# A change to a kernel

A Trainium2 kernel in raw Bass. Each change is traced through the code before it is run; then its result is given, and at the end why.

## The inputs

From the reference program:

~~~python
D_MODEL = 2048
BATCH = 1
SEQ = 256
DEPTH = 2
DEC_BATCH = 1
DEC_SEQ = 512
PAST_LEN = 128
HEAD_DIM = 64
N_HEADS_TOTAL = D_MODEL // HEAD_DIM
H_C = N_HEADS_TOTAL // 4
H_A = (N_HEADS_TOTAL - H_C) // 2
H_B = N_HEADS_TOTAL - H_C - H_A
KV_A = H_A // 4
KV_B = H_B // 4
KV_C = H_C // 4
C_PATTERNS = ((128, 1), (512, 4), (2048, 16))
N_C_GROUPS = len(C_PATTERNS)
D_MIX = (H_A + H_B + H_C) * HEAD_DIM
BLOCK = 128
WIN_A = 128
GRID_W = 64
ROPE_THETA = 10000.0
T5_BUCKETS = 32
T5_MAX_DISTANCE = 1024
N_BIAS_HEADS = H_A + N_C_GROUPS * H_C
RMS_EPS = 1e-6
NEG_INF = -1e30
SPLIT_SIZES = (
    H_A * HEAD_DIM, KV_A * HEAD_DIM, KV_A * HEAD_DIM, H_A * HEAD_DIM,
    H_B * HEAD_DIM, KV_B * HEAD_DIM, KV_B * HEAD_DIM, H_B * HEAD_DIM,
    N_C_GROUPS * H_C * HEAD_DIM, N_C_GROUPS * KV_C * HEAD_DIM, N_C_GROUPS * KV_C * HEAD_DIM, H_C * HEAD_DIM,
)
D_IN_PROJ = sum(SPLIT_SIZES)
kernel_name = "hybrid_parallel_group_encoder"
_drawn_inputs = setup_inputs
def setup_inputs(seed: int = 0) -> dict:
    key = jax.random.key(seed)
    ks = jax.random.split(key, 13)
    f32 = jnp.float32
    return {
        "x_prompt": jax.random.normal(ks[0], (BATCH, SEQ, D_MODEL), f32),
        "x_sample": jax.random.normal(ks[1], (DEC_BATCH, DEC_SEQ, D_MODEL), f32),
        "ln_g": 1.0 + 0.05 * jax.random.normal(ks[2], (DEPTH, D_MODEL), f32),
        "w_in": jax.random.normal(ks[3], (DEPTH, D_MODEL, D_IN_PROJ), f32) * D_MODEL ** -0.5,
        "q_norm_a": 1.0 + 0.05 * jax.random.normal(ks[4], (DEPTH, HEAD_DIM), f32),
        "k_norm_a": 1.0 + 0.05 * jax.random.normal(ks[5], (DEPTH, HEAD_DIM), f32),
        "sink_a": 0.5 * jax.random.normal(ks[6], (DEPTH, H_A), f32),
        "q_norm_b": 1.0 + 0.05 * jax.random.normal(ks[7], (DEPTH, HEAD_DIM), f32),
        "k_norm_b": 1.0 + 0.05 * jax.random.normal(ks[8], (DEPTH, HEAD_DIM), f32),
        "q_norm_c": 1.0 + 0.05 * jax.random.normal(ks[9], (DEPTH, HEAD_DIM), f32),
        "k_norm_c": 1.0 + 0.05 * jax.random.normal(ks[10], (DEPTH, HEAD_DIM), f32),
        "rel_bias": 0.1 * jax.random.normal(ks[11], (T5_BUCKETS, N_BIAS_HEADS), f32),
        "w_out": jax.random.normal(ks[12], (DEPTH, D_MIX, D_MODEL), f32) * D_MIX ** -0.5,
    }
def setup_inputs(seed=0):
    import zlib
    import numpy as np
    out = dict(_drawn_inputs(seed))
    spreads = {}
    factors = {'ln_g': 6.004,
     'q_norm_a': 8.0,
     'k_norm_a': 8.0,
     'sink_a': 8.0,
     'q_norm_b': 8.0,
     'k_norm_b': 8.0,
     'q_norm_c': 8.0,
     'k_norm_c': 8.0,
     'rel_bias': 8.0}
    for name, (base, spread) in spreads.items():
        noise = np.random.default_rng([zlib.crc32(name.encode()), seed]).standard_normal(out[name].shape)
        drawn = base * np.exp(spread * noise) if base else spread * noise
        out[name] = jnp.asarray(drawn.astype(out[name].dtype))
    for name, factor in factors.items():
        out[name] = (out[name] * factor).astype(out[name].dtype)
    return out
~~~

## The kernel

This version passes the check below. Parts that the changes do not touch are left out, as marked.

~~~python
import itertools
import math
from contextlib import ExitStack
import numpy as np
import concourse.bass as bass
from concourse import mybir
F32 = mybir.dt.float32
F32R = mybir.dt.float32r
ALU = mybir.AluOpType
ACT = mybir.ActivationFunctionType
AX_X = mybir.AxisListType.X
P = 128
# ... lines 13 to 15 left out
TOKENS = sum(SEQS)
TT = TOKENS // P
SEQ_TILES = ((0, 2), (2, 6))
DH = 64
H_A, H_B, H_C = 12, 12, 8
KV_A, KV_B, KV_C = 3, 3, 2
# ... lines 22 to 33 left out
UNITS = [(kind, mixer) for kind, mixer, n in UNIT_RUNS for _ in range(n)]
E = len(UNITS) * DH
KC = D // P
SLAB = 512
UPS = SLAB // DH
GATE_TILES = sum(kind == "g" for kind, _ in UNITS) * DH // P
NS_IN = (E - GATE_TILES * P) // SLAB
NS_OUT = D // SLAB
NS = NS_IN + NS_OUT
CHUNKS_IN = NS_IN * KC
KPC = SLAB // P
GATE_CHUNKS = KC // KPC
# ... lines 46 to 49 left out
HALF = TOKENS // 2
# ... lines 51 to 54 left out
SLAB_UNITS = [some(U_QA, 8), some(U_QA + 8, 4) + some(U_KA, 3) + [U_KC], some(U_QB, 8), some(U_QB + 8, 4) + some(U_KB, 3) + [U_KC + 1],
# ... lines 56 to 61 left out
    at = {}
# ... lines 63 to 70 left out
PLACE, BLOCKS, VHEADS = index_units()
# ... lines 72 to 75 left out
        kind, mixer = UNITS[unit]
# ... lines 77 to 94 left out
HEAD_RUNS = [[r for r in RUNS[s] if r[0] in "qk"] for s in range(NS_IN)]
# ... lines 96 to 106 left out
SLAB_BLOCKS = [sum(r[3] for r in HEAD_RUNS[s]) for s in range(NS_IN)]
MAX_BLOCKS = max(SLAB_BLOCKS)
TABLE_W = (1, 1, 0, 0, 0, 0)
TABLE_REACH = [(WIN_A, 1, 1), (C_PATTERNS[0][0] // 2, 1, 1)] + [
    (w // 2, hi - lo, d) for w, d in C_PATTERNS[1:] for lo, hi in SEQ_TILES]
TABLE_COLS = [(2 * w + 1) * P for w in TABLE_W]
ROW_LEN = [c + P - 1 for c in TABLE_COLS]
ROW_AT = [sum(ROW_LEN[:i]) for i in range(len(TABLE_W))]
# ... lines 115 to 125 left out
    for kind, (radius, step, dilation) in enumerate(TABLE_REACH):
        tokens = ((TABLE_W[kind] + 1) * P - 1 - np.arange(ROW_LEN[kind])) * step
        seen = (np.abs(tokens) <= radius) & (tokens % dilation == 0)
        cols = ROW_AT[kind] + np.arange(ROW_LEN[kind])
# ... lines 130 to 142 left out
        return dict(kind=kind, q=PLACE[q + 4 * j], k=PLACE[k + j], v=PLACE[v + j], j=j, g=g, table=table, reach=reach,
                    bias_head=bias_head, chunk=chunk + 2 * j)
# ... lines 145 to 151 left out
PART = 2 * DH + 4
# ... lines 153 to 156 left out
    items, steps = [], []
    for u, hp, t in order:
# ... lines 159 to 164 left out
        items.append(dict(u=u, unit=unit, kind=unit["kind"], hp=hp, t=t, step=len(steps) - 1))
    return items, steps
ITEMS, STEPS = attention_items()
N_ITEMS, N_STEPS = len(ITEMS), len(STEPS)
# ... lines 169 to 171 left out
N_PAIRS = sum(x["kind"] in "ABC" for x in ITEMS)
N_QUADS = sum(x["kind"] == "Q" for x in ITEMS)
N_MERGES = sum(x["kind"] == "C" for x in ITEMS)
# ... lines 175 to 180 left out
BIAS_SETS = [(u, hp) for u, x in enumerate(ATT_UNITS) if x["kind"] != "B" for hp in ((None,) if x["kind"] == "Q" else (0, 1))]
BIAS_NO = {x: i for i, x in enumerate(BIAS_SETS)}
BIAS_LAST = [max(i for i, st in enumerate(STEPS) if (st["u"], st["hp"]) == x) for x in BIAS_SETS]
# ... lines 184 to 186 left out
P_SLOTS = 4
# ... lines 188 to 190 left out
Q_SLOTS = 4
KV_SLOTS = 2
PART_SLOTS = 8
PART_IN_SLOTS = 3
STAT_SLOTS = 8
# ... lines 196 to 204 stand in the diff
X_LAG = 7
# ... lines 206 to 213 left out
DVE_COPIES = np.cumsum([features_first(x) or not on_act(i) for i, x in enumerate(STEPS)]).tolist()
NORMED = np.cumsum([features_first(x) for x in STEPS]).tolist()
SECTION = [max(j for j in range(i + 1) if j == 0 or features_first(STEPS[j]) != features_first(STEPS[j - 1])) for i in range(N_STEPS)]
# ... lines 217 to 228 stand in the diff
NORM_LEAD = 2
SQUARE_SLOTS = [2, 5, 8, 11]
NORM_EARLY = KC - KC // NS_OUT
PER_LOAD = 2
# ... lines 233 to 251 left out
NORM_TILES = TT // 2
# ... lines 253 to 257 left out
        for slot in sorted(POST):
# ... lines 259 to 273 left out
TAIL = 16
N_LOOP = N_STEPS + TAIL
# ... lines 276 to 287 left out
def turn_of_piece(n):
    return next(i for i, done in enumerate(PIECES_BY) if done >= n)
# ... lines 290 to 292 left out
def at_turns(turns):
    table = {}
    for what, turn in turns:
        table.setdefault(min(turn, N_LOOP - 1), []).append(what)
# ... lines 297 to 305 stand in the diff
assert all(PRODUCT_TURN[n] < min(i for i, x in GATE_DRAIN_AT.items() if (n + GATE_SLOTS, 0) in x) for n in range(GATE_TILES - GATE_SLOTS))
# ... lines 307 to 313 stand in the diff
GATE_LOADS_AT = at_items((m, SPLIT_TURN[PER_LOAD * (m - W_RAW) + PER_LOAD - 1] + 1 if PER_LOAD * (m - W_RAW) + PER_LOAD - 1 >= LEAD else 0)
                         for m in range(W_RAW, CHUNKS_GATE // PER_LOAD + W_RAW))
MIX_STORES_AT = at_items((n, PRODUCT_TURN[n] + 2) for n in range(GATE_TILES))
# ... lines 317 to 323 stand in the diff
        def dram(name, shape):
            return nc.dram_tensor(name, shape, F32, kind="Internal").ap()
        def sem(name):
            return ctx.enter_context(nc.semaphore(name))
        heads_t = dram("heads_t", [TT, P, BLOCKS * P])
# ... lines 329 to 334 left out
        top = [nc.sbuf_base]
        def sb(name, shape, dtype=F32):
            size = 4 * int(np.prod(shape[1:]))
            at = (top[0] + 31) // 32 * 32
            top[0] = at + size
            return nc.alloc_sbuf_tensor_at(name, shape, dtype, offset=at)
# ... lines 341 to 343 left out
        after = top[0]
        top[0] = first + 4 * TOKENS * (KC // 2)
# ... lines 346 to 348 left out
        top[0] = first + 4 * TOKENS * (KC + KC // 2)
        rows_sb = sb("rows_sb", [N_BIAS, ROWS_ALL])
        assert top[0] <= after
        top[0] = after
# ... lines 353 to 355 left out
        minus_one = sb("minus_one", [P, 2])
# ... lines 357 to 359 left out
        rstd_row = sb("rstd_row", [P, TOKENS])
# ... lines 361 to 368 left out
        top[0] = tables
        mix = sb("mix", [P, 2, P])
        part_sum = sb("part_sum", [P, 2, 2, P])
        merge_min = sb("merge_min", [P, PART_IN_SLOTS, 2])
        merge_w = sb("merge_w", [P, PART_IN_SLOTS, 3, 2])
        merge_d = sb("merge_d", [P, PART_IN_SLOTS, 3, 2])
        minus_max = sb("minus_max", [P, STAT_SLOTS, 2])
        denom = sb("denom", [P, STAT_SLOTS, 2])
        assert top[0] <= work, (top[0], work)
        top[0] = work
# ... lines 379 to 381 left out
        top[0] = work
# ... lines 383 to 389 left out
        ends.append(top[0])
        top[0] = work
        part_out = sb("part_out", [P, PART_SLOTS, 2, PART])
# ... lines 393 to 399 stand in the diff
        v_t = sb("v_t", [P, KV_SLOTS, TT, DH])
        v_split = sb("v_split", [P, TT, 2 * DH], F32R)
        prob = sb("prob", [P, P_SLOTS, P_COLS])
        pt_at = top[0]
# ... lines 404 to 409 stand in the diff
        gate_t = sb("gate_t", [P, GATE_SLOTS, TOKENS])
        late = max(top[0], ends[0])
        top[0] = late
        ln_rows = sb("ln_rows", [DEPTH * KC, P])
        top[0] = late
# ... lines 415 to 418 left out
        top[0] = late
# ... lines 420 to 422 left out
        bank = [ctx.enter_context(nc.psum_tensor(f"bank{i}", [P, SLAB], F32)) for i in range(8)]
# ... lines 424 to 427 left out
        o_bank = bank[4:6]
        mix_bank = bank[5]
        gate_bank = bank[6:8]
# ... lines 431 to 470 left out
        q_loaded = [sem(f"q_loaded{i}") for i in range(Q_SLOTS)]
        rstd_row_loaded = sem("rstd_row_loaded")
# ... lines 473 to 478 stand in the diff
        mix_stored = [sem(f"mix_stored{i}") for i in range(MIX_SLOTS)]
        mix_back = [sem(f"mix_back{i}") for i in range(BACK_SLOTS)]
# ... lines 481 to 484 left out
        part_loaded = [sem(f"part_loaded{i}") for i in range(PART_IN_SLOTS)]
        part_stored = [sem(f"part_stored{i}") for i in range(PART_SLOTS)]
        scored = sem("scored")
        biased = sem("biased")
        sunk = sem("sunk")
        exped = sem("exped")
# ... lines 491 to 495 left out
        merge_mins = sem("merge_mins")
# ... lines 497 to 502 stand in the diff
        v_lo_done = sem("v_lo_done")
        folded = sem("folded")
        mixed = sem("mixed")
        mix_turned = sem("mix_turned")
        x_stored = sem("x_stored")
        def prob_copied(eng, l, i):
            if features_first(STEPS[i]) or not on_act(i):
                eng.wait_ge(pt_dve, l * DVE_COPIES[-1] + DVE_COPIES[i])
            else:
                eng.wait_ge(pt_act, l * ACT_COPIES[-1] + ACT_COPIES[i])
# ... lines 513 to 530 left out
        def x_slab(l, s, last):
            cols = slice(s * SLAB, (s + 1) * SLAB)
# ... lines 533 to 583 left out
        def ends_merge(i):
            return 0 <= i < N_STEPS and STEPS[i]["last"] and STEPS[i]["kind"] == "C"
# ... lines 586 to 612 left out
            w = STEPS[i]["tiles"] * P
# ... lines 614 to 620 left out
            src = pt_bank[(l * N_STEPS + i) % PT_BANKS][:, 0:st["tiles"] * P].rearrange("p (j n) -> p j n", n=P)
            return src, parts[:, a % 2, 0:st["tiles"], st["r"], :]
# ... lines 623 to 627 left out
        def _(sp):
# ... lines 629 to 643 left out
            def store_values(l, s, t):
                sp.wait_ge(acc_copied, (l * NS_IN + s) * TT + t + 1)
                for u, n in V_RUNS[s]:
                    v0 = PLACE[SLAB_UNITS[s][u]]
                    sp.dma_start(v_rows[t * P:(t + 1) * P, v0 * DH:(v0 + n) * DH],
                                 raw[:, t, u * DH:(u + n) * DH]).then_inc(v_stored, 16)
# ... lines 650 to 662 left out
            def load_unit(l, u):
                unit = ATT_UNITS[u]
                slot, _ = kv_place(l, u)
                if u >= KV_SLOTS:
                    sp.wait_ge(pv_done, l * N_STEPS + UNIT_LAST[u - KV_SLOTS] + 1)
                elif l > 0:
                    sp.wait_ge(pv_done, l * N_STEPS)
                for part in range(2):
                    src = heads_t[:, part * DH:(part + 1) * DH, unit["k"] * P:(unit["k"] + 1) * P].rearrange("t p n -> p t n")
                    for to in range(2):
                        sp.dma_start(k_t[to * DH:(to + 1) * DH, slot, :, part, :].bitcast(F32), src)\
                            .then_inc(kv_loaded[slot], 16)
                if unit["kind"] == "Q":
                    sp.wait_ge(v_stored, 16 * (l * V_STORES + V_BEFORE_LAST))
                sp.dma_start(v_t[:, slot, :, :],
                             v_rows[:, unit["v"] * DH:(unit["v"] + 1) * DH].rearrange("(t p) n -> p t n", p=P))\
                    .then_inc(kv_loaded[slot], 16)
            def load_bias(l, b):
                u, hp = BIAS_SETS[b]
                unit = ATT_UNITS[u]
                if b >= 2:
                    sp.wait_ge(biased, l * N_STEPS + BIAS_LAST[b - 2] + 1)
                kind = unit["table"]
                w = TABLE_COLS[kind]
                for h in range(4 if hp is None else 2):
                    row = (unit["bias_head"] + (h if hp is None else 2 * hp + h)) * ROWS_ALL + ROW_AT[kind]
                    if unit["kind"] == "Q":
                        dst = bias[b % 2][:, 2 * h * w:2 * (h + 1) * w].rearrange("p (s c) -> p s c", s=2)
                        src = bass.AP(bias_rows.tensor, row, [[1, P], [ROW_LEN[kind], 2], [1, w]])
                    else:
                        dst = bias[b % 2][:, h * w:(h + 1) * w]
                        src = bass.AP(bias_rows.tensor, row, [[1, P], [1, w]])
                    sp.dma_start(dst, src).then_inc(bias_loaded[b % 2], 16)
# ... lines 696 to 714 stand in the diff
                at = l * KC + n
                sp.wait_ge(gated, at + 1)
                sp.dma_start(mix_rows[n], mixed_t[:, at % MIX_SLOTS, :]).then_inc(mix_stored[at % MIX_SLOTS], 16)
            def load_back(l, n):
                at = l * KC + n
                sp.wait_ge(mix_stored[at % MIX_SLOTS], 16 * (at // MIX_SLOTS + 1))
                if n < BACK_SLOTS:
                    sp.wait_ge(biased, l * N_STEPS + BIAS_LAST[-1] + 1)
                else:
                    sp.wait_ge(back_lo, at - BACK_SLOTS + 1)
                sp.dma_start(back[:, at % BACK_SLOTS, :], mix_rows[n]).then_inc(mix_back[at % BACK_SLOTS], 16)
            def store_part(l, it):
# ... lines 727 to 732 left out
                dst = bass.AP(part_rows.tensor, first * row + ((unit["g"] - 1) * KV_C + unit["j"]) * 2 * PART,
# ... lines 734 to 756 left out
            for l in range(DEPTH):
# ... lines 758 to 770 left out
                for slot in range(CHUNKS_IN + 1):
                    if slot % PER_LOAD == 0 and slot < CHUNKS_IN:
                        load_weights(l, slot // PER_LOAD + W_RAW)
                    if slot == KC:
# ... lines 775 to 793 stand in the diff
                        load_unit(l, u)
                    for b in BIASES_AT.get(it, ()):
                        load_bias(l, b)
                    for i in PARTS_AT.get(it, ()):
# ... lines 798 to 807 stand in the diff
                sp.wait_ge(x_stored, 16 * l * X_STORES)
                for s in range(NS_OUT):
                    for q in range(KC // PER_LOAD):
                        m = LOADS_OUT + s * (KC // PER_LOAD) + q + W_RAW
                        if m < LOADS:
                            load_weights(l, m)
# ... lines 814 to 820 stand in the diff
                        if q == 3:
# ... lines 822 to 827 left out
        def _(pe):
# ... lines 829 to 841 left out
            def norm_turns(l, k):
                s, j = divmod(k, KC // NS_OUT)
                for g in range(NORM_GROUPS):
                    tiles = (g + 1) * NORM_TILES
# ... lines 846 to 850 left out
                    dst = turn_into(i)
# ... lines 852 to 855 left out
            def head_turns(l, s, t):
# ... lines 857 to 860 left out
                for b in range(0, SLAB_BLOCKS[s], 4):
                    i = TURN_AT[l, s, t, b]
                    dst = turn_into(i)
# ... lines 864 to 866 left out
            def project_chunk(l, c):
# ... lines 868 to 874 left out
                for t in range(TT):
                    if k == 0:
                        if 0 < s < NS_IN:
# ... lines 878 to 883 stand in the diff
                    pe.matmul(acc[t][:], hi, w_hi[:, n % W_RING, :], start=(k == 0), stop=False)
# ... lines 885 to 888 left out
                if k < KC - 1:
# ... lines 890 to 896 stand in the diff
                    pe.wait_ge(w_lo_done, n + 1)
                if k == 0 and l * GATE_TILES + tile > 0:
                    pe.wait_ge(gate_scaled, 2 * (l * GATE_TILES + tile - 1) + h + 1)
                hi, lo = (w[:, n % W_RING, kk * P:(kk + 1) * P] for w in (w_hi, w_lo))
                out, tokens = gate_bank[h][:, 0:HALF], slice(h * HALF, (h + 1) * HALF)
# ... lines 902 to 906 left out
                elif h == 1 and kk == KPC - 1:
                    last.then_inc(gate_used, 1)
# ... lines 909 to 917 stand in the diff
                if i >= S_BANKS:
                    pe.wait_ge(exped if STEPS[i - S_BANKS]["kind"] == "B" else biased, n - S_BANKS + 1)
                keys = k_t[:, kv_place(l, st["u"])[0], :, :, :]
# ... lines 921 to 931 stand in the diff
            def p_turn(l, i):
                st = STEPS[i]
# ... lines 934 to 936 left out
                else:
                    pe.wait_ge(exped, n + 1)
                if i >= PT_BANKS:
                    prob_copied(pe, l, i - PT_BANKS)
                for j in range(st["tiles"]):
# ... lines 942 to 958 left out
                for j in range(st["tiles"]):
# ... lines 960 to 982 left out
                for j in range(st["tiles"]):
                    values = v_split[:, st["a"] + j, :]
                    pe.matmul(out, values, pt_hi[:, a % 2, j, :, :], start=(j == 0), stop=False)
                    last = pe.matmul(out, values, pt_lo[:, a % 2, j, :, :], start=False, stop=(j == st["tiles"] - 1))
# ... lines 987 to 993 left out
            for l in range(DEPTH):
# ... lines 995 to 1013 left out
                pe.wait_ge(acc_copied, (l + 1) * NS_IN * TT)
                for i in range(N_LOOP):
# ... lines 1016 to 1023 left out
                        p_turn(l, i - T_LAG)
                    if 0 <= i - V_LAG < N_STEPS and not features_first(STEPS[i - V_LAG]):
# ... lines 1026 to 1032 stand in the diff
                    if l + 1 < DEPTH and 0 <= k < NORM_EARLY:
                        norm_turns(l + 1, k)
        @block.scalar
        def _(act):
            def split_hi(l, c):
# ... lines 1038 to 1043 left out
                nc.scalar.copy(w_hi[:, n % W_RING, :], w_raw[:, load % W_RAW, j, :]).then_inc(w_hi_done, 1)
# ... lines 1045 to 1103 left out
            def exp_step(l, i):
# ... lines 1105 to 1116 left out
                pair = l * N_PAIRS + ITEMS[st["item"]]["pair_no"]
                cols = st["tiles"] * P + (1 if st["kind"] == "A" else 0)
                dst = src = prob[:, n % P_SLOTS, 0:cols]
# ... lines 1120 to 1128 left out
            def pt_copy(l, i):
                if features_first(STEPS[i]):
                    src, dst = turned_views(act, l, i, pt_hi)
                    nc.scalar.copy(dst, src).then_inc(pt_act, 1)
                elif on_act(i):
                    copy_pt(act, nc.scalar.copy, l, i).then_inc(pt_act, 1)
            def values_hi(l, u):
# ... lines 1136 to 1142 left out
                nc.scalar.copy(v_split[:, :, 0:DH], v_t[:, kv, :, :]).then_inc(v_hi_done, 1)
            def fold_pair(l, i):
                item = ITEMS[STEPS[i]["item"]]
                n, a = l * N_PAIRS + item["pair_no"], item["turned_no"]
                act.wait_ge(pv_done, l * N_STEPS + i + 1)
# ... lines 1148 to 1155 stand in the diff
                v = merge_w[:, m % PART_IN_SLOTS, :, :].rearrange("p g h -> p (g h)")
                nc.scalar.activation(v, v, ACT.Exp).then_inc(merge_exps, 1)
            def mix_copy(l, it):
                item = ITEMS[it]
                m, t = l * N_MERGES + item["merge_no"], item["t"]
                at = l * KC + mixed_chunk(item)
                act.wait_ge(mix_turned, m + 1)
# ... lines 1163 to 1173 stand in the diff
                gate_chunk_used(act, l, (GATE_TILES - 1) * GATE_CHUNKS + n // KPC)
                nc.scalar.copy(act_hi[:, n, :], back[:, at % BACK_SLOTS, :]).then_inc(back_hi, 1)
            for l in range(DEPTH):
# ... lines 1177 to 1203 left out
                for i in range(N_LOOP):
# ... lines 1205 to 1211 left out
                        pt_copy(l, i - T_LAG)
                    if i < N_STEPS:
# ... lines 1214 to 1224 stand in the diff
                    if l + 1 < DEPTH or c + LEAD < CHUNKS_OUT:
                        split_hi(l, OUT0 + c + LEAD)
                    if c + BACK_LEAD < KC:
# ... lines 1228 to 1234 left out
        def _(dve):
# ... lines 1236 to 1372 left out
            def invert(l, i):
                st = STEPS[i]
                pair = l * N_PAIRS + ITEMS[st["item"]]["pair_no"]
# ... lines 1376 to 1378 left out
            def values_lo(l, u):
                kv, _ = kv_place(l, u)
                dve.wait_ge(v_hi_done, l * len(TURNED_UNITS) + TURNED_UNITS.index(u) + 1)
                nc.vector.tensor_tensor(v_split[:, :, DH:2 * DH], v_t[:, kv, :, :], v_split[:, :, 0:DH].bitcast(F32),
                                        ALU.subtract).then_inc(v_lo_done, 1)
            def add_folded(l, i):
# ... lines 1385 to 1387 left out
                dve.wait_ge(folded, l * N_TURNED + a + 1)
# ... lines 1389 to 1392 left out
                    dve.wait_ge(mix_stored[at % MIX_SLOTS], 16 * (at // MIX_SLOTS))
# ... lines 1394 to 1400 stand in the diff
                dve.wait_ge(pv_done, l * N_STEPS + ITEMS[it]["step"] + 1)
                nc.vector.tensor_copy(part_out[:, q % PART_SLOTS, :, 0:2 * DH],
                                      o_bank[0][:, 0:4 * DH].rearrange("p (h n) -> p h n", h=2)).then_inc(part_taken, 1)
            def merge_minima(l, it):
                item = ITEMS[it]
                m, pair = l * N_MERGES + item["merge_no"], l * N_PAIRS + item["pair_no"]
# ... lines 1407 to 1425 stand in the diff
                    cols = slice(r * DH, (r + 1) * DH)
                    ins = nc.vector.scalar_tensor_tensor(
                        out=mix[:, m % 2, cols], in0=o[:, cols], scalar=merge_w[:, m % PART_IN_SLOTS, 2, r:r + 1],
                        in1=part_sum[:, m % 2, 0, cols], op0=ALU.mult, op1=ALU.add)
                ins.then_inc(mixed, 1)
            def scale_gate(l, n, h):
# ... lines 1432 to 1434 left out
                    dve.wait_ge(rstd_row_loaded, 16 * (l + 1))
# ... lines 1436 to 1443 stand in the diff
                nc.vector.tensor_tensor(act_lo[:, n, :], back[:, at % BACK_SLOTS, :], act_hi[:, n, :].bitcast(F32),
                                        ALU.subtract).then_inc(back_lo, 1)
            def add_residual(l, s, t):
                dve.wait_ge(acc_done, (l * NS + NS_IN + s) * TT + t + 1)
# ... lines 1448 to 1450 left out
                nc.vector.tensor_tensor(v, acc[t][:], v, ALU.add).then_inc(acc_added, 1)
            for l in range(DEPTH):
# ... lines 1453 to 1482 left out
                for i in range(N_LOOP):
# ... lines 1484 to 1495 left out
                    if 0 <= i - T_LAG < N_STEPS:
# ... lines 1497 to 1507 stand in the diff
                    if s > 0 and k == 0:
# ... lines 1509 to 1519 left out
        def _(pool):
            nc.gpsimd.memset(half[:], -0.5)
            nc.gpsimd.memset(minus_one[:], -1.0).then_inc(rstd_chain, 1)
# ... lines 1523 to 1536 left out
            def head_rstd(l, s, t):
# ... lines 1538 to 1543 left out
                nc.gpsimd.tensor_tensor(v, v, half[:, 0:(b - a) // DH], ALU.pow).then_inc(rstd_done, 1)
            def gain(l, s, t):
                n = HEAD_AT[l, s, t]
                pool.wait_ge(scaled, n + 1)
                for kind, mixer, u, m in HEAD_RUNS[s]:
                    v = y[:, n % 2, u * DH:(u + m) * DH].rearrange("p (h d) -> p h d", d=DH)
                    g = gains[:, GAIN[kind, mixer], :].unsqueeze(1).broadcast_to([P, m, DH])
                    ins = nc.gpsimd.tensor_tensor(v, v, g, ALU.mult)
                ins.then_inc(gained, 1)
            def normalise(l, i):
                st = STEPS[i]
                n = l * N_STEPS + i
                pair = l * N_PAIRS + ITEMS[st["item"]]["pair_no"]
                pool.wait_ge(recips, l * NORMED[-1] + NORMED[i])
# ... lines 1558 to 1566 stand in the diff
                    pool.wait_ge(mix_copied, l * N_MERGES + TT * (n + 1 - sum(c < n for c in TURNED_CHUNKS)))
                v = mixed_t[:, at % MIX_SLOTS, :]
                nc.gpsimd.tensor_tensor(v, v, gate_t[:, at % GATE_SLOTS, :], ALU.mult).then_inc(gated, 1)
            def merge(l, it):
# ... lines 1571 to 1610 stand in the diff
                for slot in range(CHUNKS_IN):
                    for step, s, t in POST.get(slot, ()):
# ... lines 1613 to 1615 left out
                            gain(l, s, t)
# ... lines 1617 to 1624 stand in the diff
SET_LOADS = 16 * 3
V_STORES = TT * sum(len(V_RUNS[s]) for s in range(NS_IN))
# ... lines 1627 to 1650 left out
        args.append(nc.dram_tensor(name, a.shape, F32, kind="ExternalInput").ap())
    outs = [("y_prompt", (1, SEQS[0], D)), ("y_sample", (1, SEQS[1], D))]
    for name, shape in outs:
        args.append(nc.dram_tensor(name, shape, F32, kind="ExternalOutput").ap())
# ... lines 1655 to 1657 left out
~~~

## The check

Each version is built for the chip and then run in the instruction-level simulator with its race detector on. The run must end, and the outputs must be finite and agree with the reference within bounds. A version can fail by a data race, a semaphore race, a deadlock, NaN or inf, wrong values, a read of memory that it has not written, or a refusal by the build. The simulator fills memory that was never written with NaN and refuses most reads of bytes that still belong to an earlier tile.

## Change 1, to the kernel above

~~~diff
--- before.py
+++ after.py
@@ -196,9 +196,10 @@
 MIX_SLOTS = 2
 GATE_SLOTS = 2
 BACK_SLOTS = 2
-BACK_LEAD = 2
+BACK_LEAD = 4
 MIN_LAG = 1
 MERGE_LAG = 1
+WEIGHT_LAG = 2
 T_LAG = 3
 V_LAG = 4
 MIX_LAG = 5
@@ -217,12 +218,6 @@
 UNIT_START = [min(i for i, st in enumerate(STEPS) if st["u"] == u) for u in range(len(ATT_UNITS))]
 TURNED_UNITS = [u for u, x in enumerate(ATT_UNITS) if x["kind"] in "AB"]
 VALUES_AT = {UNIT_START[u] + PAIR_LAG: u for u in TURNED_UNITS}
-Q_SLOT = [2 * (i % 2) if x["kind"] == "Q" else i % Q_SLOTS for i, x in enumerate(ITEMS)]
-Q_LOADS = [sum(Q_SLOT[j] == Q_SLOT[i] for j in range(i + 1)) for i in range(N_ITEMS)]
-Q_TOTAL = [Q_SLOT.count(i) for i in range(Q_SLOTS)]
-def q_taken(it):
-    return {Q_SLOT[it], Q_SLOT[it] + (ITEMS[it]["kind"] == "Q")}
-Q_FORMER = [max((j for j in range(i) if q_taken(j) & q_taken(i)), default=None) for i in range(N_ITEMS)]
 W_RAW = 3
 W_RING = 5
 LEAD = 3
@@ -297,9 +292,11 @@
     return table
 SPLIT_TURN = {c: turn_of_piece(split_after(c)) + (1 if split_after(c) else 0) for c in range(LEAD, CHUNKS_GATE + LEAD)}
 SPLIT_AT = at_turns(SPLIT_TURN.items())
-GATE_DRAIN_AT = at_turns(((n, h), turn_of_piece((2 * n + h + 1) * KC) + 1) for n in range(GATE_TILES) for h in range(2))
-SILU_TURN = [turn_of_piece((2 * n + 2) * KC) + 2 for n in range(GATE_TILES)]
-SILU_AT = at_turns(enumerate(SILU_TURN))
+PIECE_END = [[(2 * n + (2 if n == GATE_TILES - 1 else h + 1)) * KC for h in range(2)] for n in range(GATE_TILES)]
+DRAIN_TURN = {(n, h): turn_of_piece(PIECE_END[n][h]) + 1 for n in range(GATE_TILES) for h in range(2)}
+GATE_DRAIN_AT = at_turns(DRAIN_TURN.items())
+TANH_AT = at_turns((x, turn + 1 + (x[0] == GATE_TILES - 1) * x[1]) for x, turn in DRAIN_TURN.items())
+SILU_TURN = [DRAIN_TURN[n, 1] + 3 for n in range(GATE_TILES)]
 CHUNK_LAST = [max(x["step"] for x in ITEMS if x["kind"] != "Q" and CHUNK_ORDER.index(x["unit"]["chunk"] + x["hp"]) == n) for n in range(KC)]
 PRODUCT_TURN = [max(SILU_TURN[n], CHUNK_LAST[n] + X_LAG) + 1 for n in range(GATE_TILES)]
 PRODUCT_AT = at_turns(enumerate(PRODUCT_TURN))
@@ -307,7 +304,7 @@
 def at_items(turns):
     table = {}
     for what, turn in turns:
-        it = next((i for i in range(Q_SLOTS, N_ITEMS) if ITEMS[Q_FORMER[i]]["step"] >= turn), N_ITEMS)
+        it = next((i for i in range(Q_SLOTS, N_ITEMS) if ITEMS[i - Q_SLOTS]["step"] >= turn), N_ITEMS)
         table.setdefault(it, []).append(what)
     return table
 FIRST_LOADS = W_RAW
@@ -317,7 +314,8 @@
 PARTS_AT = at_items((i, x["step"] + MIX_LAG) for i, x in enumerate(ITEMS) if x["kind"] == "Q")
 UNITS_AT = at_items((u, UNIT_LAST[u - KV_SLOTS] + V_LAG + 1) for u in range(KV_SLOTS, len(ATT_UNITS)))
 BIASES_AT = at_items((b, BIAS_LAST[b - 2] + 1) for b in range(2, len(BIAS_SETS)))
-MIX_BACK_AT = at_items((n, BIAS_LAST[-1] + 12) for n in range(BACK_SLOTS))
+MIX_BACK_AT = at_items((n, BIAS_LAST[-1] + 12 if n < BACK_SLOTS else N_LOOP) for n in range(BACK_LEAD))
+BACK_AT = at_turns((n, turn_of_piece((GATE_TILES - 1) * 2 * KC + 2 * KPC) + 1 + 2 * n) for n in range(BACK_SLOTS))
 def build(nc, x_prompt, x_sample, ln_g, w_in, q_norm_a, k_norm_a, sink_a, q_norm_b, k_norm_b,
           q_norm_c, k_norm_c, rel_bias, w_out, selector, rope, identity, y_prompt, y_sample):
     with ExitStack() as ctx:
@@ -393,7 +391,8 @@
         top[0] = work
         mixed_t = sb("mixed_t", [P, MIX_SLOTS, TOKENS])
         part_in = sb("part_in", [P, PART_IN_SLOTS, 2, PART])
-        fold = sb("fold", [DH, 2, 2 * P])
+        fold = sb("fold", [DH, 2 * P])
+        tanh_t = sb("tanh_t", [P, HALF])
         top[0] = max(top[0], heads_from)
         q_t = sb("q_t", [P, Q_SLOTS, 2, P], F32R)
         k_t = sb("k_t", [P, KV_SLOTS, TT, 2, P], F32R)
@@ -404,6 +403,8 @@
         pt_hi = sb("pt_hi", [P, 2, 4, 2, P], F32R)
         pt_lo = sb("pt_lo", [P, 2, 4, 2, P], F32R)
         pt_end = top[0]
+        top[0] = pt_end - 4 * Q_SLOTS * 4 * P
+        quad_t = sb("quad_t", [P, Q_SLOTS, 4, P], F32R)
         top[0] = pt_at
         prob_t = sb("prob_t", [P, PT_SLOTS, 4 * P])
         top[0] = max(top[0], pt_end)
@@ -473,6 +474,8 @@
         gate_used = sem("gate_used")
         gate_acc = sem("gate_acc")
         gate_scaled = sem("gate_scaled")
+        gate_tanh = sem("gate_tanh")
+        gate_chain = sem("gate_chain")
         gate_done = sem("gate_done")
         gated = sem("gated")
         mix_copied = sem("mix_copied")
@@ -497,6 +500,7 @@
         merge_args = sem("merge_args")
         merge_exps = sem("merge_exps")
         merge_chain = sem("merge_chain")
+        merge_parts = sem("merge_parts")
         recips = sem("recips")
         normed = sem("normed")
         v_hi_done = sem("v_hi_done")
@@ -696,19 +700,20 @@
             def load_item(l, it):
                 item = ITEMS[it]
                 unit, t, hp = item["unit"], item["t"], item["hp"]
-                if Q_FORMER[it] is not None:
-                    sp.wait_ge(scored, l * N_STEPS + ITEMS[Q_FORMER[it]]["step"] + 1)
+                n = l * N_ITEMS + it
+                if it >= Q_SLOTS:
+                    sp.wait_ge(scored, l * N_STEPS + ITEMS[it - Q_SLOTS]["step"] + 1)
                 b0, nb = (unit["q"], 4) if hp is None else (unit["q"] + 2 * hp, 2)
-                slot = Q_SLOT[it]
-                sp.dma_start(q_t[:, slot:slot + nb // 2, :, :].bitcast(F32).rearrange("p s h c -> p (s h c)"),
-                             heads_t[t, :, b0 * P:(b0 + nb) * P]).then_inc(q_loaded[slot], 16)
+                dst = (quad_t if hp is None else q_t)[:, n % Q_SLOTS, :, :]
+                sp.dma_start(dst.bitcast(F32).rearrange("p h c -> p (h c)"),
+                             heads_t[t, :, b0 * P:(b0 + nb) * P]).then_inc(q_loaded[n % Q_SLOTS], 16)
                 if item["kind"] == "C":
                     m = l * N_MERGES + item["merge_no"]
                     if m % N_MERGES == 0:
                         for i in range(PART_SLOTS):
                             sp.wait_ge(part_stored[i], 16 * (l + 1) * (N_QUADS // PART_SLOTS))
                     if m >= PART_IN_SLOTS:
-                        sp.wait_ge(merge_chain, 7 * (m - PART_IN_SLOTS + 1))
+                        sp.wait_ge(merge_parts, 2 * (m - PART_IN_SLOTS + 1))
                     sp.dma_start(part_in[:, m % PART_IN_SLOTS, :, :],
                                  part_rows[t * P:(t + 1) * P, :, unit["j"], hp, :]).then_inc(part_loaded[m % PART_IN_SLOTS], 16)
             def store_mixed(l, n):
@@ -775,19 +780,19 @@
                         turn_rstd(l)
                     stores(l, slot)
                 heads_in_dram(sp, l)
-                for t in range(TT):
-                    store_values(l, NS_IN - 1, t)
                 if l == 0:
                     sp.wait_ge(rows_stored, 16)
                 load_bias(l, 0)
-                for it in range(N_ITEMS + 1):
-                    if it == 0:
-                        load_unit(l, 0)
+                load_unit(l, 0)
+                for it in range(Q_SLOTS):
+                    load_item(l, it)
+                for t in range(TT):
+                    store_values(l, NS_IN - 1, t)
+                load_unit(l, 1)
+                load_bias(l, 1)
+                for it in range(Q_SLOTS, N_ITEMS + 1):
                     if it < N_ITEMS:
                         load_item(l, it)
-                    if it == 1:
-                        load_unit(l, 1)
-                        load_bias(l, 1)
                     for u in UNITS_AT.get(it, ()):
                         if ATT_UNITS[u]["kind"] != "Q":
                             sp.wait_ge(v_stored, 16 * V_STORES * (l + 1))
@@ -798,10 +803,10 @@
                         store_part(l, i)
                     for m in GATE_LOADS_AT.get(it, ()):
                         load_weights(l, CHUNKS_IN // PER_LOAD + m)
+                    for n in MIX_BACK_AT.get(it, ()):
+                        load_back(l, n)
                     for n in MIX_STORES_AT.get(it, ()):
                         store_mixed(l, n)
-                    for n in MIX_BACK_AT.get(it, ()):
-                        load_back(l, n)
                 sp.wait_ge(pv_done, (l + 1) * N_STEPS)
                 for i in range(MIX_SLOTS):
                     sp.wait_ge(mix_stored[i], 16 * (((l + 1) * KC - 1 - i) // MIX_SLOTS + 1))
@@ -814,7 +819,7 @@
                         elif l + 1 < DEPTH:
                             load_weights(l + 1, m - LOADS)
                         if s == 0:
-                            for n in range(BACK_SLOTS + q * PER_LOAD, min(KC, BACK_SLOTS + (q + 1) * PER_LOAD)):
+                            for n in range(BACK_LEAD + q * PER_LOAD, min(KC, BACK_LEAD + (q + 1) * PER_LOAD)):
                                 load_back(l, n)
                         if q == 1 and s >= 1:
                             store_x(l, s - 1)
@@ -878,6 +883,13 @@
                             pe.wait_ge(acc_copied, (l * NS_IN + s - 1) * TT + t + 1)
                         elif s > NS_IN:
                             pe.wait_ge(acc_added, (l * NS_OUT + s - NS_IN - 1) * TT + t + 1)
+                        elif s == NS_IN and t == 0:
+                            pe.wait_ge(exped, (l + 1) * N_STEPS)
+                        elif s == NS_IN and t == 2:
+                            prob_copied(pe, l, N_STEPS - 2)
+                            prob_copied(pe, l, N_STEPS - 1)
+                        elif s == NS_IN and t == 4:
+                            pe.wait_ge(mixed, (l + 1) * N_PAIRS)
                         elif s == 0 and l > 0:
                             pe.wait_ge(acc_added, (l * NS_OUT - 1) * TT + t + 1)
                     hi, lo = (tokens_of(a, k, t, s in INTERLEAVED) for a in (act_hi, act_lo))
@@ -890,7 +902,10 @@
                     last.then_inc(w_used, 1)
             def gate_piece(l, p):
                 tile, rest = divmod(p, 2 * KC)
-                h, k = divmod(rest, KC)
+                if tile < GATE_TILES - 1:
+                    h, k = divmod(rest, KC)
+                else:
+                    k, h = divmod(rest, 2)
                 part, kk = divmod(k, KPC)
                 n = l * CHUNKS + CHUNKS_IN + tile * GATE_CHUNKS + part
                 if h == 0 and kk == 0:
@@ -909,9 +924,9 @@
             def scores(l, i):
                 st = STEPS[i]
                 n = l * N_STEPS + i
-                slot = Q_SLOT[st["item"]]
+                it = l * N_ITEMS + st["item"]
                 if st["r"] != 1:
-                    pe.wait_ge(q_loaded[slot], 16 * (l * Q_TOTAL[slot] + Q_LOADS[st["item"]]))
+                    pe.wait_ge(q_loaded[it % Q_SLOTS], 16 * (it // Q_SLOTS + 1))
                     if st["t"] == 0 and st["hp"] != 1:
                         kv, times = kv_place(l, st["u"])
                         pe.wait_ge(kv_loaded[kv], 16 * 5 * times)
@@ -921,11 +936,11 @@
                 dst = s_bank[n % S_BANKS]
                 if st["kind"] == "Q":
                     for h in range(4):
-                        q, out = q_t[:, slot + h // 2, h % 2, :], dst[:, h * P:(h + 1) * P]
+                        q, out = quad_t[:, it % Q_SLOTS, h, :], dst[:, h * P:(h + 1) * P]
                         pe.matmul(out, q, keys[:, st["a"], 0, :], start=True, stop=False)
                         last = pe.matmul(out, q, keys[:, st["a"], 1, :], start=False, stop=True)
                 else:
-                    q, out = q_t[:, slot, st["r"], :], dst[:, 0:st["tiles"] * P]
+                    q, out = q_t[:, it % Q_SLOTS, st["r"], :], dst[:, 0:st["tiles"] * P]
                     pe.matmul(out, q, keys[:, st["a"]:st["b"], 0, :], start=True, stop=False)
                     last = pe.matmul(out, q, keys[:, st["a"]:st["b"], 1, :], start=False, stop=True)
                 last.then_inc(scored, 1)
@@ -1026,7 +1041,6 @@
                         pv(l, i - V_LAG)
                     if ends_merge(i - X_LAG):
                         mix_turn(l, STEPS[i - X_LAG]["item"])
-                pe.wait_ge(mixed, (l + 1) * N_PAIRS)
                 for c in range(OUT0, CHUNKS):
                     project_chunk(l, c)
                     k = c - (CHUNKS - KC) - 1
@@ -1148,8 +1162,8 @@
                 if item["pair_no"] == 0:
                     act.wait_ge(v_stored, 16 * V_STORES * (l + 1))
                 if n >= 1:
-                    act.wait_ge(mixed, n - 1)
-                nc.scalar.copy(fold[:, a % 2, :], o_bank[a % 2][DH:P, 0:2 * P]).then_inc(folded, 1)
+                    act.wait_ge(mixed, n)
+                nc.scalar.copy(fold[:], o_bank[a % 2][DH:P, 0:2 * P]).then_inc(folded, 1)
             def merge_exp(l, it):
                 m = l * N_MERGES + ITEMS[it]["merge_no"]
                 act.wait_ge(merge_args, 2 * m + 2)
@@ -1163,11 +1177,13 @@
                 if t == 0 and at >= MIX_SLOTS:
                     act.wait_ge(mix_stored[at % MIX_SLOTS], 16 * (at // MIX_SLOTS))
                 nc.scalar.copy(mixed_t[:, at % MIX_SLOTS, t * P:(t + 1) * P], mix_bank[:, 0:P]).then_inc(mix_copied, 1)
-            def silu(l, n):
-                at = l * GATE_TILES + n
-                act.wait_ge(gate_scaled, 2 * at + 2)
-                v = gate_t[:, at % GATE_SLOTS, :]
-                nc.scalar.activation(v, v, ACT.Silu).then_inc(gate_done, 1)
+            def gate_tanh_half(l, n, h):
+                at = 2 * (l * GATE_TILES + n) + h
+                act.wait_ge(gate_scaled, at + 1)
+                if at >= 1:
+                    act.wait_ge(gate_done, at)
+                nc.scalar.activation(tanh_t[:], gate_t[:, at // 2 % GATE_SLOTS, h * HALF:(h + 1) * HALF], ACT.Tanh)\
+                    .then_inc(gate_tanh, 1)
             def back_hi_part(l, n):
                 at = l * KC + n
                 act.wait_ge(mix_back[at % BACK_SLOTS], 16 * (at // BACK_SLOTS + 1))
@@ -1214,11 +1230,13 @@
                         exp_step(l, i)
                     if ends_merge(i - MERGE_LAG):
                         merge_exp(l, STEPS[i - MERGE_LAG]["item"])
-                    for n in SILU_AT.get(i, ()):
-                        silu(l, n)
+                    for n, h in TANH_AT.get(i, ()):
+                        gate_tanh_half(l, n, h)
+                    for n in BACK_AT.get(i, ()):
+                        back_hi_part(l, n)
                     if ends_merge(i - X_LAG):
                         mix_copy(l, STEPS[i - X_LAG]["item"])
-                for n in range(BACK_LEAD):
+                for n in range(BACK_SLOTS, BACK_LEAD):
                     back_hi_part(l, n)
                 for c in range(CHUNKS_OUT):
                     s, k = divmod(c, KC)
@@ -1394,7 +1412,7 @@
                 for r in range(2):
                     cols = slice(r * P, (r + 1) * P)
                     ins = nc.vector.tensor_tensor(mixed_t[r * DH:(r + 1) * DH, at % MIX_SLOTS, t * P:(t + 1) * P],
-                                                  o_bank[a % 2][0:DH, cols], fold[:, a % 2, cols], ALU.add)
+                                                  o_bank[a % 2][0:DH, cols], fold[:, cols], ALU.add)
                 ins.then_inc(mixed, 1)
             def take_part(l, it):
                 q = l * N_QUADS + ITEMS[it]["quad_no"]
@@ -1407,19 +1425,43 @@
                 slot = m % PART_IN_SLOTS
                 dve.wait_ge(part_loaded[slot], 16 * (m // PART_IN_SLOTS + 1))
                 if m >= PART_IN_SLOTS:
-                    dve.wait_ge(merge_args, 2 * (m - PART_IN_SLOTS + 1))
+                    dve.wait_ge(merge_parts, 2 * (m - PART_IN_SLOTS + 1))
                 least = merge_min[:, slot, :]
                 nc.vector.tensor_tensor(least, part_in[:, slot, 0, 2 * DH:2 * DH + 2], part_in[:, slot, 1, 2 * DH:2 * DH + 2],
                                         ALU.min).then_inc(merge_mins, 1)
                 dve.wait_ge(merge_mins, 2 * m + 1)
                 dve.wait_ge(biased, l * N_STEPS + item["step"] + 1)
                 nc.vector.tensor_tensor(least, least, minus_max[:, pair % STAT_SLOTS, :], ALU.min).then_inc(merge_mins, 1)
+                dve.wait_ge(merge_mins, 2 * m + 2)
+                w = merge_w[:, slot, :, :]
+                nc.vector.tensor_tensor(w[:, 0:2, :], least.unsqueeze(1).broadcast_to([P, 2, 2]),
+                                        part_in[:, slot, :, 2 * DH:2 * DH + 2], ALU.subtract).then_inc(merge_args, 1)
+                nc.vector.tensor_tensor(w[:, 2, :], least, minus_max[:, pair % STAT_SLOTS, :], ALU.subtract)\
+                    .then_inc(merge_args, 1)
+            def merge_weights(l, it):
+                item = ITEMS[it]
+                m, pair = l * N_MERGES + item["merge_no"], l * N_PAIRS + item["pair_no"]
+                slot = m % PART_IN_SLOTS
+                w, d = merge_w[:, slot, :, :], merge_d[:, slot, :, :]
+                dve.wait_ge(merge_exps, m + 1)
+                nc.vector.tensor_tensor(d[:, 0:2, :], w[:, 0:2, :], part_in[:, slot, :, 2 * DH + 2:PART], ALU.mult)
+                nc.vector.tensor_tensor(d[:, 2, :], w[:, 2, :], denom[:, pair % STAT_SLOTS, :], ALU.mult)\
+                    .then_inc(merge_chain, 1)
+                dve.wait_ge(merge_chain, 5 * m + 1)
+                nc.vector.tensor_tensor(d[:, 0, :], d[:, 0, :], d[:, 1, :], ALU.add).then_inc(merge_chain, 1)
+                dve.wait_ge(merge_chain, 5 * m + 2)
+                nc.vector.tensor_tensor(d[:, 0, :], d[:, 0, :], d[:, 2, :], ALU.add).then_inc(merge_chain, 1)
+                dve.wait_ge(merge_chain, 5 * m + 3)
+                nc.vector.reciprocal(d[:, 0, :], d[:, 0, :]).then_inc(merge_chain, 1)
+                dve.wait_ge(merge_chain, 5 * m + 4)
+                nc.vector.tensor_tensor(w, w, d[:, 0, :].unsqueeze(1).broadcast_to([P, 3, 2]), ALU.mult)\
+                    .then_inc(merge_chain, 1)
             def finish_item(l, it):
                 item = ITEMS[it]
                 o = o_bank[0][:, 0:2 * DH]
                 m = l * N_MERGES + item["merge_no"]
                 dve.wait_ge(pv_done, l * N_STEPS + item["step"] + 1)
-                dve.wait_ge(merge_chain, 7 * m + 7)
+                dve.wait_ge(merge_parts, 2 * m + 2)
                 if m >= 2:
                     dve.wait_ge(mix_turned, m - 1)
                 for r in range(2):
@@ -1436,8 +1478,8 @@
                 if at >= GATE_SLOTS:
                     dve.wait_ge(gated, at - GATE_SLOTS + 1)
                 tokens = slice(h * HALF, (h + 1) * HALF)
-                nc.vector.tensor_tensor(gate_t[:, at % GATE_SLOTS, tokens], gate_bank[h][:, 0:HALF], rstd_row[:, tokens],
-                                        ALU.mult).then_inc(gate_scaled, 1)
+                nc.vector.scalar_tensor_tensor(out=gate_t[:, at % GATE_SLOTS, tokens], in0=gate_bank[h][:, 0:HALF], scalar=0.5,
+                                               in1=rstd_row[:, tokens], op0=ALU.mult, op1=ALU.mult).then_inc(gate_scaled, 1)
             def back_lo_part(l, n):
                 at = l * KC + n
                 dve.wait_ge(back_hi, at + 1)
@@ -1497,11 +1539,15 @@
                         pt_copy(l, i - T_LAG)
                     if ends_merge(i - MIN_LAG):
                         merge_minima(l, STEPS[i - MIN_LAG]["item"])
+                    if ends_merge(i - WEIGHT_LAG):
+                        merge_weights(l, STEPS[i - WEIGHT_LAG]["item"])
                     if ends_pair(i - FOLD_LAG):
                         add_folded(l, i - FOLD_LAG)
                     for n, h in GATE_DRAIN_AT.get(i, ()):
                         scale_gate(l, n, h)
-                for n in range(BACK_LEAD):
+                    for n in BACK_AT.get(i, ()):
+                        back_lo_part(l, n)
+                for n in range(BACK_SLOTS, BACK_LEAD):
                     back_lo_part(l, n)
                 for c in range(CHUNKS_OUT):
                     s, k = divmod(c, KC)
@@ -1558,9 +1604,16 @@
                 v = prob[:, n % P_SLOTS, 0:st["tiles"] * P]
                 nc.gpsimd.tensor_scalar(v, v, denom[:, pair % STAT_SLOTS, st["r"]:st["r"] + 1], None, ALU.mult)\
                     .then_inc(normed, 1)
+            def gate_silu(l, n, h):
+                at = 2 * (l * GATE_TILES + n) + h
+                pool.wait_ge(gate_tanh, at + 1)
+                v = gate_t[:, at // 2 % GATE_SLOTS, h * HALF:(h + 1) * HALF]
+                nc.gpsimd.tensor_tensor(tanh_t[:], tanh_t[:], v, ALU.mult).then_inc(gate_chain, 1)
+                pool.wait_ge(gate_chain, at + 1)
+                nc.gpsimd.tensor_tensor(v, v, tanh_t[:], ALU.add).then_inc(gate_done, 1)
             def gate_product(l, n):
                 at = l * GATE_TILES + n
-                pool.wait_ge(gate_done, at + 1)
+                pool.wait_ge(gate_done, 2 * (at + 1))
                 if n in TURNED_CHUNKS:
                     pool.wait_ge(mixed, l * N_PAIRS + TT * (n + 1))
                 else:
@@ -1571,40 +1624,18 @@
                 item = ITEMS[it]
                 m, pair = l * N_MERGES + item["merge_no"], l * N_PAIRS + item["pair_no"]
                 slot = m % PART_IN_SLOTS
-                part, w, d = part_in[:, slot, :, :], merge_w[:, slot, :, :], merge_d[:, slot, :, :]
-                pool.wait_ge(merge_mins, 2 * m + 2)
-                if m >= PART_IN_SLOTS:
-                    pool.wait_ge(mixed, pair - PART_IN_SLOTS + 1)
-                least = merge_min[:, slot, :]
-                nc.gpsimd.tensor_tensor(w[:, 0:2, :], least.unsqueeze(1).broadcast_to([P, 2, 2]),
-                                        part[:, :, 2 * DH:2 * DH + 2], ALU.subtract).then_inc(merge_args, 1)
-                nc.gpsimd.tensor_tensor(w[:, 2, :], least, minus_max[:, pair % STAT_SLOTS, :], ALU.subtract)\
-                    .then_inc(merge_args, 1)
-                pool.wait_ge(merge_exps, m + 1)
-                pool.wait_ge(exped, l * N_STEPS + item["step"] + 1)
-                nc.gpsimd.tensor_tensor(d[:, 0:2, :], w[:, 0:2, :], part[:, :, 2 * DH + 2:PART], ALU.mult)
-                nc.gpsimd.tensor_tensor(d[:, 2, :], w[:, 2, :], denom[:, pair % STAT_SLOTS, :], ALU.mult)\
-                    .then_inc(merge_chain, 1)
-                pool.wait_ge(merge_chain, 7 * m + 1)
-                nc.gpsimd.tensor_tensor(d[:, 0, :], d[:, 0, :], d[:, 1, :], ALU.add).then_inc(merge_chain, 1)
-                pool.wait_ge(merge_chain, 7 * m + 2)
-                nc.gpsimd.tensor_tensor(d[:, 0, :], d[:, 0, :], d[:, 2, :], ALU.add).then_inc(merge_chain, 1)
-                pool.wait_ge(merge_chain, 7 * m + 3)
-                nc.gpsimd.tensor_tensor(d[:, 0, :], d[:, 0, :], minus_one[:, 0:2], ALU.pow).then_inc(merge_chain, 1)
-                pool.wait_ge(merge_chain, 7 * m + 4)
-                nc.gpsimd.tensor_tensor(w, w, d[:, 0, :].unsqueeze(1).broadcast_to([P, 3, 2]), ALU.mult)\
-                    .then_inc(merge_chain, 1)
-                pool.wait_ge(merge_chain, 7 * m + 5)
+                part, w = part_in[:, slot, :, :], merge_w[:, slot, :, :]
+                pool.wait_ge(merge_chain, 5 * m + 5)
                 if m >= 2:
                     pool.wait_ge(mixed, pair - 1)
                 for r in range(2):
                     cols = slice(r * DH, (r + 1) * DH)
                     ins = nc.gpsimd.tensor_tensor(part_sum[:, m % 2, :, cols], part[:, :, cols],
                                                   w[:, 0:2, r:r + 1].broadcast_to([P, 2, DH]), ALU.mult)
-                ins.then_inc(merge_chain, 1)
-                pool.wait_ge(merge_chain, 7 * m + 6)
+                ins.then_inc(merge_parts, 1)
+                pool.wait_ge(merge_parts, 2 * m + 1)
                 nc.gpsimd.tensor_tensor(part_sum[:, m % 2, 0, :], part_sum[:, m % 2, 0, :], part_sum[:, m % 2, 1, :],
-                                        ALU.add).then_inc(merge_chain, 1)
+                                        ALU.add).then_inc(merge_parts, 1)
             for l in range(DEPTH):
                 norm_rstd(l)
                 pool.wait_ge(gains_scaled, l + 1)
@@ -1617,8 +1648,10 @@
                 for i in range(N_LOOP):
                     if 0 <= i - NORM_LAG < N_STEPS and features_first(STEPS[i - NORM_LAG]):
                         normalise(l, i - NORM_LAG)
-                    if ends_merge(i - MERGE_LAG):
-                        merge(l, STEPS[i - MERGE_LAG]["item"])
+                    if ends_merge(i - WEIGHT_LAG):
+                        merge(l, STEPS[i - WEIGHT_LAG]["item"])
+                    for n, h in TANH_AT.get(i, ()):
+                        gate_silu(l, n, h)
                     for n in PRODUCT_AT.get(i, ()):
                         gate_product(l, n)
 ROW_PIECES = -(-ROWS_ALL // SLAB)
~~~

### Trace

1. The diff, hunk by hunk.
- Constants: `BACK_LEAD` 2→4, new `WEIGHT_LAG`=2.
- The `Q_SLOT` tables go; slots become n % 4.
- Gate turns: `PIECE_END`, `DRAIN_TURN`, `TANH_AT`, `SILU_TURN`.
- `at_items` looks back four items. `MIX_BACK_AT` covers four chunks, and `BACK_AT` is new.
- SBUF: `fold` is halved, `tanh_t` is new, `quad_t` lies over the `pt_lo` end.
- Semaphores: `gate_tanh`, `gate_chain`, `merge_parts`.
- SP: new load order, and backs before mix stores.
- PE: acc waits per t, last gate tile k-major, quads read from `quad_t`.
- ACT: fold waits one pair more, Tanh replaces Silu, early `back_hi_part`.
- DVE: merge weights move here, and the gate is scaled by 0.5.
- Pool: `gate_silu` and a shorter `merge`.

2. Query slots. N_ITEMS is 24 quads + 36 + 36 + 24 pairs = 120. Item n loads slot n % 4 and PE waits `16 * (it // Q_SLOTS + 1)`: item 0 waits 16, item 4 waits 32, item 120 (layer 1) waits 496, after 30 loads of slot 0. The reload of item 4 waits `scored` for item 0's last step. `scored` is attached to a matmul, and the Trainium skill's TensorE page says matmuls complete in program order. Layer 1's first four loads follow `sp.wait_ge(pv_done, (l + 1) * N_STEPS)`. Counts and slots agree.

3. `quad_t` takes 4·4·4·128 = 8192 bytes ending at `pt_end`. `pt_hi` and `pt_lo` are each 2·4·2·128·4 = 8192 bytes, so `quad_t` is exactly `pt_lo`. Can `pt_lo` be written while a quad waits to be scored? `pt_lo` belongs to kinds A and B. Units 0 and 1 are loaded with only the `V_BEFORE_LAST` wait of kind Q, so quads lead. The write of `pt_lo` follows a PE turn, behind all earlier quad scores in the PE stream. In layer 1 the loads follow `pv_done`, which covers the last `pt_lo` read. `prob_t` shares the start of `pt_hi`; it reaches `quad_t` only if PT_SLOTS exceeds 4, and that line is left out.

4. SP order. `load_bias(l, 0)`, `load_unit(l, 0)` and four items now precede the last `store_values`, which reads `raw`. Could they overwrite `raw`? Formerly the stores were issued but never awaited before the same loads, so no completion ordered them then either. `top[0] = max(top[0], heads_from)` sets `q_t`, `k_t` and `v_t` apart, and `quad_t` lies above them. `heads_in_dram` precedes all of this. The wait on `V_BEFORE_LAST` for unit 0 now comes before any last-slab increment, which makes it cleaner.

5. `tanh_t` is at work + 6144 + 3168 + 1024 = 10336, for 1536 bytes, ending at 11872. The old `fold` ended at 11360. Does it meet `raw` while the last value store is in flight? `fold_pair` waits for all `v_stored`, and `gate_tanh_half` has no such wait. The first Tanh could come during the quads. The placement of `raw` and of `heads_from` is left out, as is most of the code ordering the first writes to this region. `part_out` starts at the same `work`, and the printed `take_part` writes its first 8448 bytes with no `v_stored` wait, so either the region is clear of `raw` or a left-out wait orders it. This stays open as the main risk.

6. Single `fold`. ACT waits `mixed >= n`, so every previous pair was added before the copy. For n = 1, `mixed` must be 1, given by DVE's add of pair 0, which waits `folded` 1. No cycle.

7. Gate halves. Half `at` waits `gate_scaled` at+1 and `gate_done` at. Pool multiplies, waits `gate_chain` at+1, then adds and increments `gate_done` to at+1. With h = x/2 in `gate_t`, h·tanh(h)+h is silu(x). The product waits 2·(at+1). DVE's operands are PSUM and SBUF, Pool's both SBUF: legal. In tile 15 both halves drain at one turn, and Tanh follows one and two turns later in both the ACT and Pool tables. `SILU_TURN` = drain + 3 lies after both.

8. Last gate tile, k-major: pieces 480, 481 are k=0, h=0 and 1, in separate banks 6 and 7. The weight wait stays at h=0, kk=0, and `gate_used` at h=1, kk=3 comes after both halves have read the part. After 8 pieces, chunks 0–3 are spent, and `BACK_AT` uses that point. `back_hi_part` still waits `gate_chunk_used` for part n//4.

9. Backs 2 and 3 load at it = N_ITEMS, before the withheld mix stores. Is there a deadlock? `load_back(l, 2)` waits `back_lo` 1, then 2, both inside the DVE loop. DVE's chunk 15 writes need the store of chunk 13: CHUNK_LAST 191, product near 199, store near 201, issued before the final index if the left-out gate schedule does not delay it. The store of 14 is needed by no add of this layer. Gate weights are issued before the backs at the same index. No cycle shows.

10. Merge. DVE writes `w` at lag 1 after `merge_parts >= 2 * (m - 2)`, so Pool finished slot m−3, and `finish_item` of m−3 precedes on DVE. `merge_exp` waits `merge_args` 2m+2. `merge_weights` waits `merge_exps` m+1; ACT is FIFO and that exp follows `exp_step`, so `denom` is written. The chain counts five increments: waits 5m+1 to 5m+4, Pool 5m+5. Each dependent DVE operation has its semaphore wait. `merge_parts` makes two per merge, matched by waits 2m+1 and 2m+2. `part_in` reload waits the first and second Pool steps; DVE's reads precede through `merge_chain`.

11. PSUM at the output projection. Bank group t=0 waits all `exped`, t=2 both last `prob_copied`, t=4 all `mixed`. If B is last, ACT reads the score banks directly and `exped` covers them. The `pt_dve` wait covers the lo split, which subtracts hi. Bank 5 is also `mix_bank`, read by ACT's `mix_copy`. The bias-based back schedule of `BIAS_LAST[-1] + 12`, with the two early backs taken inside the loop, fits B last, with merges over well before. The item order is left out.

12. Weighing. No printed line gives a certain failure. The riskiest new access is the ACT write of `tanh_t` against the stores of `raw`; reuse of its own bytes closes by `act.wait_ge(gate_done, at)`, while overlap with `raw` depends on unprinted placement. Second comes bank 5. Counts, slots, algebra and PSUM waits all agree, so the forecast is a pass, with a data race as the main alternative.

Verdict before the run: it passes the check (chance of passing: 60 in 100).

### Result

The version deadlocked.

~~~text
DeadlockException: Deadlock detected!
simulate(): machine quiescent with 18 timeline(s) still parked — deadlock:
  Core 0: PE waits for DVE, DVE waits for ACT, ACT waits for PE.
  Core 0: PE is stuck at I-10106 (Matmult, kernel.py:917): gate_scale
~~~

## Trying a fix

PE stops in `gate_piece` at a wait on `gate_scaled` (the name is cut as `gate_scale`, no count is shown); PE waits for DVE, DVE for ACT, ACT for PE. `k, h = divmod(rest, 2)` set it off. Piece 479 finishes half 1 of tile 14, and piece 481 already restarts that bank, so it waits for 2·14+1+1 = 30 in layer 0. `DRAIN_TURN` puts that drain one turn after piece 479. DVE likely reaches it only after work that needs ACT, which needs work PE has still to issue. Half-major order left 16 pieces between them. A repair can delay half 1's first piece past the drain turn while freeing part 0 early. Skewing the last tile by parts does both; draining in the same turn could close another cycle.

~~~diff
--- before.py
+++ after.py
@@ -296,4 +296,7 @@
 DRAIN_TURN = {(n, h): turn_of_piece(PIECE_END[n][h]) + 1 for n in range(GATE_TILES) for h in range(2)}
 GATE_DRAIN_AT = at_turns(DRAIN_TURN.items())
+LAST_SKEW = next((s for s in range(1, KC // KPC) if turn_of_piece((GATE_TILES - 1) * 2 * KC + s * KPC + 1) > DRAIN_TURN[GATE_TILES - 2, 1] + 1),
+                 KC // KPC)
+LAST_PIECES = sorted(((h, k) for h in range(2) for k in range(KC)), key=lambda x: (x[1] // KPC + LAST_SKEW * x[0], -x[0], x[1]))
 TANH_AT = at_turns((x, turn + 1 + (x[0] == GATE_TILES - 1) * x[1]) for x, turn in DRAIN_TURN.items())
 SILU_TURN = [DRAIN_TURN[n, 1] + 3 for n in range(GATE_TILES)]
@@ -316,5 +319,5 @@
 BIASES_AT = at_items((b, BIAS_LAST[b - 2] + 1) for b in range(2, len(BIAS_SETS)))
 MIX_BACK_AT = at_items((n, BIAS_LAST[-1] + 12 if n < BACK_SLOTS else N_LOOP) for n in range(BACK_LEAD))
-BACK_AT = at_turns((n, turn_of_piece((GATE_TILES - 1) * 2 * KC + 2 * KPC) + 1 + 2 * n) for n in range(BACK_SLOTS))
+BACK_AT = at_turns((n, turn_of_piece((GATE_TILES - 1) * 2 * KC + (LAST_SKEW + 1) * KPC) + 1 + 2 * n) for n in range(BACK_SLOTS))
 def build(nc, x_prompt, x_sample, ln_g, w_in, q_norm_a, k_norm_a, sink_a, q_norm_b, k_norm_b,
           q_norm_c, k_norm_c, rel_bias, w_out, selector, rope, identity, y_prompt, y_sample):
@@ -906,5 +909,5 @@
                     h, k = divmod(rest, KC)
                 else:
-                    k, h = divmod(rest, 2)
+                    h, k = LAST_PIECES[rest]
                 part, kk = divmod(k, KPC)
                 n = l * CHUNKS + CHUNKS_IN + tile * GATE_CHUNKS + part
~~~

Half 1 of the last tile now starts at least two turns after its bank's drain turn, unless the fallback restores half-major order. Parts are still first read by half 0 and released by half 1, in order, and none is released later than in half-major order. `BACK_AT` follows the release of part 0. The remaining risk is a fault the deadlock hid: `tanh_t` over `raw`, bank 5, or the early backs. That risk is considerable. Chance of passing: 70 in 100.

The patched version passed the check.

The pass confirms that moving the restart of bank 7 later removes the deadlock; the patched version was not run on a chip. The patch cures the fault by distance in the piece order, with no added wait. `LAST_SKEW` depends on the left-out `PIECES_BY`, so no printed line tells how far half 1 trails, or whether the fallback to half-major order applied. A skew above 1 frees part 0 later than change 1 meant. A skew of 1 leaves the turns of `BACK_AT` as they were; a larger one shifts them, and that shift was not tested alone.

## Why change 1 failed

The rule that decides comes from the code: streams that run in order must not wait in a circle. A PE wait may stand ahead of later PE work only if the drain it awaits needs none of that work. DVE issues `scale_gate` late in its turn, after `pt_copy`, the merge work and `add_folded`. The message names the circle by engine only, and much of the code of these waits is left out, so which wait ties DVE to ACT, and ACT to PE, is not shown. Before the change, the 16 pieces of the other half stood between the end of a half and its bank's next use, which left the drain room to arrive. A chip would hang too: the Trainium skill's TensorE page lets only LDWEIGHTS move ahead, never matmuls (not run).

The trace in hindsight. Step 8 went wrong. It checked the weight wait and `gate_used`, but never the other printed wait of that function, `pe.wait_ge(gate_scaled, ...)`, which stands in the kernel listing just below the lines of that hunk. It took separate banks for freedom, though bank 7 still held (14, 1). Putting h=1, k=0 and tile 15 into that wait, and setting the result beside `DRAIN_TURN`'s `+ 1` and the place of `scale_gate` after `add_folded`, would have shown that PE may wait for a drain that stands a turn later in the schedule; the turn of piece 481 itself depends on the left-out `PIECES_BY`.

Step 9 looked for cycles among the SP loads and the mixed chunks only. Its number 191 rests on the left-out item order, and the circle it looked for is not the one that the message reports. Step 12's forecast of a pass, drawn from counts and waits that agree, falls with step 8: the count of 30 is right, and it is the order that closes the circle. The risks it ranked, `tanh_t` against `raw` and bank 5, concern placements and waits that the repair leaves alone (it can shift only the turns of `BACK_AT` and the pieces of the last gate tile), and the patched version that carries them passed.

To carry over. When a change reorders work so that the first write to a reused buffer, such as a PSUM bank, comes sooner, or the drain of its former contents later, recompute the wait for those contents. Compare the turn in which the writer reaches it with the turn and place of the drain on the other engine, including what that drain stands behind.
